# A change to a kernel

A Trainium2 kernel in Tile. Each change is traced through the code before it is run; then its result is given, and at the end why.

## The inputs

From the reference program:

~~~python
D_MODEL = 1024
BATCH = 1
SEQ = 256
DEPTH = 1
CTX_LEN = 256
GRID_W = 64
EXPAND = 2
D_INNER = EXPAND * D_MODEL
D_FOURIER = D_INNER // 4
FOURIER_GROUP = 64
N_FOURIER_GROUPS = D_FOURIER // FOURIER_GROUP
D_SSD = D_INNER - D_FOURIER
SSD_HEAD_DIM = 64
N_SSD_HEADS = D_SSD // SSD_HEAD_DIM
N_BC_GROUPS = 4
HEADS_PER_GROUP = N_SSD_HEADS // N_BC_GROUPS
D_STATE = 128
CONV_K = 3
CONV_CH = D_SSD + 2 * N_BC_GROUPS * D_STATE
CHUNK = 128
D_PROJ = 2 * D_FOURIER + D_SSD + CONV_CH + 2 * N_SSD_HEADS
PROJ_SPLITS = (D_FOURIER, 2 * D_FOURIER, 2 * D_FOURIER + D_SSD, 2 * D_FOURIER + D_SSD + CONV_CH)
EPS = 1e-6
DEPTH_2 = 2
ATTN_BLOCK = 128
ROPE_BASE = 10000.0
RMS_EPS = 1e-6
DIFF_HEADS = 4
DIFF_HEAD_DIM = 64
NA_HEADS = 8
NA_HEAD_DIM = 64
NA_WIN_ROWS_MAX = 8
NA_WIN_COLS = 16
MLA_HEADS = 8
MLA_Q_RANK = 256
MLA_KV_RANK = 128
MLA_NOPE_DIM = 64
MLA_ROPE_DIM = 32
MLA_V_DIM = 64
RET_HEADS = 4
RET_QK_DIM = 64
RET_V_DIM = 128
RET_CHUNK = 128
N_EXPERTS = 16
def setup_inputs(seed=0):
    out = dict(first_inputs(seed))
    for name, value in second_inputs(seed + 1).items():
        if name != "x":
            out[name + "_2"] = value
    return out
def setup_inputs(seed=0):
    import zlib
    import numpy as np
    out = dict(_drawn_inputs(seed))
    spreads = {}
    factors = {'ctx': 7.348,
     'c_ctx': 8.0,
     'norm_w': 2.762,
     'conv_b': 5.532,
     'd_skip': 4.593,
     'ssd_norm_w': 3.82,
     'b_fourier': 8.0,
     'ada_b_2': 3.713,
     'norm_mix_2': 8.0,
     'norm_ffn_2': 7.07,
     'final_norm_2': 2.709,
     'diff_lambda_2': 4.645,
     'diff_subln_2': 8.0,
     'na_rpb_2': 8.0,
     'mla_q_norm_2': 8.0,
     'mla_kv_norm_2': 8.0}
    for name, (base, spread) in spreads.items():
        noise = np.random.default_rng([zlib.crc32(name.encode()), seed]).standard_normal(out[name].shape)
        drawn = base * np.exp(spread * noise) if base else spread * noise
        out[name] = jnp.asarray(drawn.astype(out[name].dtype))
    for name, factor in factors.items():
        out[name] = (out[name] * factor).astype(out[name].dtype)
    return out
~~~

## The kernel

This version passes the check below. Parts that the changes do not touch are left out, as marked.

~~~python
import math
from contextlib import ExitStack
import numpy as np
import concourse.bass as bass
import concourse.tile as tile
from concourse import mybir
from concourse._compat import with_exitstack
import concourse._compat as _compat
def _quiet(msg, *args, **kwargs):
    pass
_compat.warn_once_per_call_stack = _quiet
_compat.log.warn_once_per_call_stack = _quiet
try:
    import concourse.bass as _b
    _b.log.warn_once_per_call_stack = _quiet
except Exception:
    pass
F32 = mybir.dt.float32
F32R = mybir.dt.float32r
AF = mybir.ActivationFunctionType
OP = mybir.AluOpType
AX = mybir.AxisListType
PSUM = bass.MemoryType.PSUM
EPS = 1e-6
NRING = 4
NHI = 4
def _constants():
# ... lines 28 to 32 left out
    iota1 = np.tile(np.arange(1, 33, dtype=f), (128, 1))
# ... lines 34 to 77 left out
    even = np.concatenate([np.tile(c64, (2, 1)), np.tile(s64, (2, 1)), perm, na.reshape(128, 128), flip], 1)
# ... lines 79 to 95 left out
def kernel_body(ctx, tc, A, out, dbg=None):
    nc = tc.nc
    dbg = dbg or {}
    V, S, G, PE = nc.vector, nc.scalar, nc.gpsimd, nc.tensor
    def enter(stack=None, **kw):
        return (stack or ctx).enter_context(tc.tile_pool(**kw))
# ... lines 102 to 106 left out
    PS = {"turn": 0, "stack": ExitStack()}
    def banks(**n):
        PS["stack"].close()
        PS["stack"] = ExitStack()
        PS["turn"] += 1
        PS["pool"] = enter(PS["stack"], name=f"ps{PS['turn']}", bufs=1, space=PSUM, reuse_waits="tile")
        PS["n"] = n
    def ps_(tag):
        return PS["pool"].tile([128, 512], F32, name="ps_" + tag, tag=tag, bufs=PS["n"][tag])
    def psa():
        return ps_("a")
    def psb():
        return ps_("b")
    banks(a=4, b=4)
    def mm(o, l, r, start=True, stop=True, **kw):
        PE.matmul(o, l, r, start=start, stop=stop, **kw)
    flip_eng = [0]
    def evac(o, i):
        flip_eng[0] ^= 1
        if flip_eng[0]:
            S.activation(o, i, AF.Copy)
        else:
            V.tensor_copy(o, i)
    def affine(o, i, scale, shift):
        flip_eng[0] ^= 1
        if flip_eng[0]:
            S.activation(o, i, AF.Identity, bias=shift, scale=scale)
        else:
            V.tensor_scalar(o, i, scale, shift, op0=OP.mult, op1=OP.add)
    def scaled(o, i, scale):
        flip_eng[0] ^= 1
        if flip_eng[0]:
            S.activation(o, i, AF.Copy, scale=scale)
        else:
            V.tensor_scalar(o, i, scale, None, op0=OP.mult)
    def dump(name, ap):
        if name in dbg:
            S.dma_start(dbg[name], ap)
    def bcast(ap, shape):
        return ap.to_broadcast(shape)
    def load_w(src, parts, k0=0, k=8):
        n = sum(m for _, m in parts)
        w = ring.tile([128, 2048], F32, name="w", tag="w")
        wv = w[:, :k * n].rearrange("p (k n) -> p k n", k=k)
        sv = src.rearrange("(k p) n -> p k n", p=128)[:, k0:k0 + k]
        o = 0
        for c0, m in parts:
            nc.sync.dma_start(wv[:, :, o:o + m], sv[:, :, c0:c0 + m])
            o += m
        return wv
    flip_lo = [0]
    hi_tags = ["wi", "wh"]
    def split(wv):
        k, n = wv.shape[1], wv.shape[2]
        hi_tags.append(hi_tags.pop(0))
        t = hring.tile([128, 2, 1024], F32R, name="wh", tag=hi_tags[0])
        hv, lo = (t[:, i, :k * n].rearrange("p (k n) -> p k n", k=k) for i in range(2))
        S.activation(hv, wv, AF.Copy)
        flip_lo[0] = (flip_lo[0] + 1) % 3
        (G if flip_lo[0] == 0 else V).tensor_tensor(lo, wv, hv, op=OP.subtract)
        return hv, lo
    def mm3(o, l, r, start, stop):
        mm(o, l[0], r[0], start, False)
        mm(o, l[0], r[1], False, False)
        mm(o, l[1], r[0], False, stop)
    ALL = slice(None)
    def cut(pair, *idx):
        return [t[idx] for t in pair]
    def products(wv, outs, first=True, last=True):
        k, n = wv.shape[1], wv.shape[2]
        kh = max(1, min(k, 1024 // n))
        for k0 in range(0, k, kh):
            k1 = min(k, k0 + kh)
            part = split(wv[:, k0:k1])
            for o, f in outs:
                for i in range(k0, k1):
                    l, r = f(i, cut(part, ALL, i - k0))
                    mm3(o, l, r, first and i == 0, last and i == k - 1)
            yield
    def now(gen):
        for _ in gen:
            pass
    def as_rows(yT, c0, n, k0=0):
        return lambda k, w: (cut(w, ALL, slice(c0, c0 + 128)), cut(yT, ALL, k0 + k, n if isinstance(n, slice) else slice(0, n)))
    def as_cols(yT, t, k0=0, c=ALL):
        return lambda k, w: (cut(yT, ALL, k0 + k, slice(128 * t, 128 * t + 128)), cut(w, ALL, c))
    kb = pers.tile([128, 672], F32, name="kb")
# ... lines 194 to 196 left out
    ones = pers.tile([128, 128], F32, name="ones")
    misc = pers.tile([128, 5], F32, name="misc")
    mhalf = misc[:, 0:1]
    def tr(o, i):
        n = i.shape[0]
        PE.transpose(o, i, ident[:n, :n])
    def tr_at(o, i):
        n = i.shape[0]
        mm(o, i, ident[:n, :n])
    VC = pers.tile([128, 96], F32, name="VC")
    BC = pers.tile([128, 120], F32, name="BC")
    SC = pers.tile([128, 8, 2, 32], F32, name="SC")
    x = pers.tile([128, 2, 1024], F32, name="x")
    M1 = pers.tile([128, 24, 2], F32, name="M1")
    M2 = [pers.tile([128, 48, 2], F32, name=f"M2_{l}") for l in range(2)]
    MS = pers.tile([128, 5, 8, 2], F32, name="MS")
    def tokens(ap):
        return ap.rearrange("o (t p) d -> p (o t) d", p=128)
    hts = ExitStack()
    htp = enter(hts, name="hTp", bufs=1, side="right", reuse_waits="tile")
    hT = [htp.tile([128, 8, 512], F32R, name=f"hT{i}") for i in range(2)]
    CV = htp.tile([128, 200], F32, name="CV")
    pro = ExitStack()
    pp = enter(pro, name="pro", bufs=1, reuse_waits="tile")
    cx = pp.tile([128, 2, 1024], F32, name="cx")
    v1 = pp.tile([128, 128], F32, name="v1")
    v2 = pp.tile([128, 2, 128], F32, name="v2")
    v4 = pp.tile([128, 128], F32, name="v4")
    v5 = pp.tile([24, 256], F32, name="v5")
    def rows_in(t, r0, ap, eng=G):
        n = ap.shape[0]
        eng.dma_start(t[r0:r0 + n, :], ap)
        return r0 + n
    def conditions(i, names, engs):
        v = pp.tile([16, 128], F32, name=f"v0{i}")
# ... lines 232 to 256 left out
    VCI = {"norm_w": 0}
# ... lines 258 to 290 left out
    def vcol(name, i):
        c = VCI[name] + i
        return VC[:, c:c + 1]
    early = {}
    def ada_early(l, s, slots):
        src = A["ada_w_2"][l].rearrange("(k p) n -> p k n", p=128)
        early[l, s] = []
        for b in range(2):
            pool, tag = slots[b]
            w = pool.tile([128, 2048], F32, name="wm", tag=tag).rearrange("p (k n) -> p k n", k=4)
            nc.sync.dma_start(w, src[:, 4 * b:4 * b + 4, 512 * s:512 * s + 512])
            early[l, s].append(w)
    def in_pairs(j, n=128):
        c = 256 * (j // 2) + j % 2
        return slice(c, c + 2 * n - 1, 2)
    def ada(src, s, pair, cols, bias, between=None, bank=None, ws=None):
# ... lines 307 to 317 left out
        r = rowp.tile([128, 512], F32, name="ra", tag="r")
# ... lines 319 to 324 left out
    def ada1(s, bank=None, between=None):
        ada(w_ada, s, 0, M1, BC[:, 0:24], between, bank)
    def ada2(l, s):
        ada(A["ada_w_2"][l], s, 1, M2[l], BC[:, 24 + 48 * l:72 + 48 * l], ws=early.pop((l, s), None))
    def scale_cols(i, sc, name, off, c=slice(0, 8)):
        n = c.stop - c.start
        o = VCI[name] + off + c.start
        V.scalar_tensor_tensor(MS[:, i, c], sc[:, c], 1.0, bcast(VC[:, o:o + n, None], [128, n, 2]),
                               op0=OP.add, op1=OP.mult)
    def diag(col, h):
        t = rowp.tile([128, 512], F32, name="dg", tag="r")
        G.tensor_tensor(t.rearrange("p (a b) -> p a b", a=4), bcast(ident[:, None, :], [128, 4, 128]),
                        bcast(col[:, 4 * h:4 * h + 4, None], [128, 4, 128]), op=OP.mult)
        return t
    def gate_bcast(o, col, h):
        p = psb()
        mm(p, ones, diag(col, h))
        evac(o, p)
    powed = [None]
    def rstd(ss, n, width, q=None):
        m = sm.tile([128, n], F32, name="ms")
        V.tensor_scalar(m, ss, 1.0 / width, EPS, op0=OP.mult, op1=OP.add)
        if q is None:
            q = sm.tile([128, n], F32, name="rs")
        powed[0] = G.tensor_tensor(q, m, bcast(mhalf, [128, n]), op=OP.pow).ins
        return q
    def normed(o, src, junk=None):
        ss = sm.tile([128, 2, 2], F32, name="ss4")
# ... lines 353 to 364 left out
    def mod_T(xn, dst, i, shift, st):
        for kk in range(4):
# ... lines 367 to 371 left out
            t = rowp.tile([128, 512], F32, name="r", tag="r").rearrange("p (j n) -> p j n", j=2)
# ... lines 373 to 384 left out
        V.tensor_scalar(m, z, 0.0, None, op0=OP.max)
        V.tensor_scalar(u, z, 0.0, None, op0=OP.min)
        V.tensor_tensor(u, u, m, op=OP.subtract)
        S.activation(e, u, AF.Exp)
        V.tensor_scalar(u, e, 1.0, None, op0=OP.add)
        S.activation(l, u, AF.Ln)
        V.tensor_scalar(d, u, -1.0, None, op0=OP.add)
        V.tensor_scalar(g, d, 0.0, None, op0=OP.is_equal)
        V.tensor_tensor(d, d, g, op=OP.add)
        V.reciprocal(d, d)
        V.tensor_tensor(l, l, d, op=OP.mult)
        V.tensor_tensor(l, l, g, op=OP.add)
        V.tensor_tensor(l, l, e, op=OP.mult)
        V.tensor_tensor(m, m, l, op=OP.add)
        return m
    xn = pp.tile([128, 2, 1024], F32, name="xn")
    cn = pp.tile([128, 2, 1024], F32, name="cn")
    hf = pp.tile([128, 8, 512], F32, name="hf")
# ... lines 403 to 407 left out
    after = powed[0]
# ... lines 409 to 414 left out
    def mod_half(i):
        scale_cols(0, M1[:, 8:16, :], "norm_w", 0, slice(4 * i, 4 * i + 4))
        for k in range(4 * i, 4 * i + 4):
            t = rowp.tile([128, 512], F32, name="r", tag="r")
            for st in range(2):
                c = slice(256 * st, 256 * st + 256)
                V.tensor_scalar(t[:, c], hf[:, k, c], MS[:, 0, k, st:st + 1], M1[:, k, st:st + 1], op0=OP.mult, op1=OP.add)
            S.activation(hT[0][:, k], t, AF.Copy)
            (G if k % 2 else V).tensor_tensor(hT[1][:, k], t, hT[0][:, k], op=OP.subtract)
    def chan2(parts, n):
        ps = [psa()[:, 0:n] for j in range(2)]
        return ps, products(load_w(w_in, parts),
                            [(ps[j], as_rows(hT, 128 * j, n)) for j in range(2)])
    mod_half(0)
    started = [chan2([(256 * j, 256)], 256) for j in range(1)]
    for ps, g_ in started:
# ... lines 431 to 447 left out
    hp = sp.tile([128, 2, 48], F32, name="hp")
    dsk = sp.tile([128, 24], F32, name="dsk")
    def bc_rows(src, n):
        return bass.AP(tensor=src.tensor, offset=src.offset, ap=[[0, 128], [1, n]])
# ... lines 452 to 454 left out
    trr = sp.tile([128, 2, 128], F32R, name="trr")
    V.tensor_copy(trr, tri[:, 2:4])
    ah = [sp.tile([128, 2, 48], F32R, name=f"ah{i}") for i in range(2)]
    dt = sp.tile([128, 4, 48], F32, name="dt")
    a = sp.tile([128, 4, 48], F32, name="a")
    ea = sp.tile([128, 6, 48], F32, name="ea")
    ws = sp.tile([128, 3, 48], F32, name="ws")
    def time_steps():
# ... lines 463 to 465 left out
        r = rowp.tile([128, 512], F32, name="r", tag="r")
# ... lines 467 to 470 left out
        w7 = fp_.tile([128, 7, 192], F32, name="w7", tag="uc")
# ... lines 472 to 479 left out
    def decay_sums():
        p = psb()
        def asum(c0, mat, tile_i, d, start=True, stop=True):
            mm(p[:, c0 + 24 * d:c0 + 24 * d + 24], mat, a[:, tile_i, 24 * d:24 * d + 24], start=start, stop=stop)
        for c in range(2):
# ... lines 485 to 500 left out
    def heads(t, g):
        return t.rearrange("p (d g r) -> p d g r", d=2, g=4)[:, :, g, :, None]
    def conv(ps, ch, dst=None):
        acc = wk.tile([128, 512], F32, name="acc", bufs=3)
        has_ctx = dst is None
        n = 512 if has_ctx else 256
        def tap(i, j):
            c = (3 * i + j) * 20 + ch
            return CV[:, c:c + 1]
# ... lines 510 to 531 left out
    def some_ada(n):
        for _ in range(min(n, len(todo))):
            f = todo.pop(0)
            f[0](*f[1:])
    def out_part(yT, k0, nk, first):
        for h in range(2):
            w = load_w(w_out, [(512 * h, 512)], k0=k0, k=nk)
            ps = [psa() for t in range(2)]
            yield from products(w, [(ps[t], as_cols(yT, t)) for t in range(2)])
            for t in range(2):
                d = acc_o[:, t, 512 * h:512 * h + 512]
                if first:
                    evac(d, ps[t])
                else:
                    V.tensor_tensor(d, d, ps[t], op=OP.add)
    fs = ExitStack()
    fp_ = enter(fs, name="b1f", bufs=1, reuse_waits="tile")
    wdt = fp_.tile([128, 8, 48], F32, name="wdt")
    S.dma_start(wdt, w_in.rearrange("(k p) n -> p k n", p=128)[:, :, 5120:5168])
    wdh = fp_.tile([128, 8, 48], F32R, name="wdh")
    S.activation(wdh, wdt, AF.Copy)
    wdl = fp_.tile([128, 8, 48], F32R, name="wdl")
    V.tensor_tensor(wdl, wdt, wdh, op=OP.subtract)
    def fourier():
        kd = fp_.tile([128, 1280], F32, name="kd")
# ... lines 557 to 559 left out
        uT = fp_.tile([128, 4, 256], F32, name="uT")
        zT = fp_.tile([128, 4, 256], F32, name="zT")
# ... lines 562 to 568 left out
        uc = fp_.tile([128, 2, 2, 512], F32, name="uc", tag="uc")
        mT = fp_.tile([128, 4, 256], F32, name="mT")
        xf = [fp_.tile([128, 4, 256], F32R, name=f"xf{i}") for i in range(2)]
# ... lines 572 to 604 left out
    def hd(ap):
        return ap.rearrange("p (r e) -> p r e", e=64)
    def hd2(ap):
        return ap.rearrange("p d (r e) -> p d r e", e=64)
    GA = {}
    def dense_group(g):
        gp = (wa, wb)[g % 2]
        xs = gp.tile([128, 4, 384], F32, name="xs")
        Bt = gp.tile([128, 4, 128], F32, name="Bt")
        bT = gp.tile([128, 256], F32, name="bT")
        cT = gp.tile([128, 256], F32, name="cT")
        zs = gp.tile([128, 2, 384], F32, name="zs")
# ... lines 617 to 631 left out
        ps = psa()[:, 0:256]
        yield from products(load_w(w_in, [(4608 + 128 * g, 128)]), [(ps, as_rows(hT, 0, 256))])
        conv(ps, 16 + g, cT)
        ps = [psa()[:, 0:384] for t in range(2)]
# ... lines 636 to 641 left out
    def decay_group(g):
        for c in range(2):
            parts = []
            for d in range(2):
                hi_tags.append(hi_tags.pop(0))
                t = hring.tile([128, 2, 1024], F32R, name="wh", tag=hi_tags[0])
# ... lines 648 to 664 left out
    def ssd_group(g):
        xs, Bt, bT, cT, zs = GA.pop(g)
        def weighted(src, w):
            t = wk.tile([128, 2, 384], F32, name="w3")
            G.tensor_tensor(hd2(t), src, bcast(w, [128, 2, 6, 64]), op=OP.mult)
            return t
        h0 = GA["wm"].tile([128, 2, 384], F32, name="h0")
        xw = [weighted(bcast(hd(xs[:, 2 + i])[:, None], [128, 2, 6, 64]), heads(ws[:, 1 + i], g)) for i in range(2)]
        cb = GA["wm"].tile([128, 2, 2, 128], F32, name="cb")
        ps = psb()
# ... lines 675 to 679 left out
        def mask(c):
            w = wk.tile([128, 2, 384], F32, name="w3").rearrange("p a (r l) -> p (a r) l", l=128)
            for r in range(6):
                h = 6 * g + r
                S.activation(w[:, r], cb[:, c, 0], AF.Copy, scale=dt[:, c, h:h + 1])
                V.scalar_tensor_tensor(w[:, r], cb[:, c, 1], dt[:, c, 24 + h:25 + h], w[:, r], op0=OP.mult, op1=OP.add)
            V.tensor_tensor(GA["mt"][:, c], GA["mt"][:, c], w, op=OP.mult)
# ... lines 687 to 694 left out
        hs = GA["wm"].tile([128, 2, 384], F32, name="hs")
# ... lines 696 to 703 left out
        gy = GA["wm"].tile([128, 2, 384], F32, name="gy")
        ss = sm.tile([128, 2], F32, name="ssg")
        for c in range(2):
# ... lines 707 to 709 left out
            y = GA["wm"].tile([128, 2, 384], F32, name="y")
# ... lines 711 to 717 left out
            yield
            py = psb()
            for r in range(6):
                mm(py[:, 64 * r:64 * r + 64], GA["mt"][:, c, r], xs[:, c, 64 * r:64 * r + 64])
            V.tensor_tensor(y[:, 0], y[:, 0], py[:, 0:384], op=OP.add)
            V.tensor_tensor(gy[:, c], y[:, 0], zs[:, c], op=OP.mult)
            S.activation(y[:, 1], gy[:, c], AF.Square, accum_out=ss[:, c:c + 1])
# ... lines 725 to 729 left out
        xg = [GA["wm"].tile([128, 3, 256], F32R, name=f"xg{i}") for i in range(2)]
# ... lines 731 to 739 left out
    def out_group(g):
        yield from out_part(GA.pop(g), 4 + 3 * g, 3, False)
# ... lines 742 to 756 left out
    def chain(*gens):
        for g_ in gens:
            yield from g_
    def open_wm():
        fs.close()
        GA["wm"] = enter(b1, name="b1m", bufs=1, reuse_waits="tile")
        GA["mt"] = GA["wm"].tile([128, 2, 6, 128], F32, name="mt")
        yield
# ... lines 765 to 769 left out
    c_n = tcp.tile([128, 2, 1024], F32, name="c_n")
    def ctx_norm():
        nc.sync.dma_start(c_n, tokens(A["ctx_2"]))
        yield
        normed(c_n, c_n, psb)
        yield
    for g in range(3):
        prev = [out_group(g - 1)] if g else []
        more = [ctx_norm()] if g == 1 else []
# ... lines 779 to 791 left out
    def pair8(pool, tag):
        return [pool.tile([128, 8, 256], F32R, name=f"{tag}{i}", tag=f"{tag}{i}") for i in range(2)]
    def even_dense(st, eT, KV, Q, rope=None):
        def chan(i, dst, scale, rot):
            for j2 in range(2):
                ps = [psa()[:, 0:256] for j in range(2)]
                yield from products(load_w(e_in, [(512 * i + 256 * j2, 256)]),
                                    [(ps[j], as_rows(eT, 128 * j, 256)) for j in range(2)])
                for j in range(2):
# ... lines 801 to 805 left out
                    if rot:
# ... lines 807 to 809 left out
                        t = rowp.tile([128, 512], F32, name="tmp", tag="r")
# ... lines 811 to 813 left out
        def tok(i, dst):
            for j in range(2):
                ps = [psa()[:, 0:256] for t in range(2)]
                yield from products(load_w(e_in, [(512 * i + 256 * j, 256)]),
                                    [(ps[t], as_cols(eT, t)) for t in range(2)])
                for t in range(2):
                    evac(dst[:, 512 * t + 256 * j:512 * t + 256 * j + 256], ps[t])
# ... lines 821 to 831 left out
    Qc = e1.tile([128, 8, 256], F32, name="Q", tag="q1")
    KVc = e2.tile([128, 4, 1024], F32, name="KV", tag="kv1")
# ... lines 834 to 838 left out
    xr = bo.tile([128, 2, 1024], F32, name="xr")
    S.dma_start(xr, tokens(A["x"]))
    fnw = bo.tile([128, 1024], F32, name="fnw")
    S.dma_start(fnw, bc_rows(A["final_norm_w"], 1024))
    ss = sm.tile([128, 2], F32, name="ss")
    for h in range(2):
        g1t = bo.tile([128, 512], F32, name="g1t", bufs=2)
# ... lines 846 to 856 left out
    def out_proj(pool, yT, src, col, dst, gts=None):
        for h in range(2 if gts is not None else 0):
            gate_bcast(gts[:, h], col, h)
        for h in range(2):
            if gts is None:
                gt = pool.tile([128, 512], F32, name="gt")
                gate_bcast(gt, col, h)
            else:
                gt = gts[:, h]
            ps = [psa() for t in range(2)]
            for b in range(2):
                w = load_w(src, [(512 * h, 512)], k0=4 * b, k=4)
                yield from products(w, [(ps[t], as_cols(yT, t, 4 * b)) for t in range(2)], b == 0, b == 1)
            for t in range(2):
                d = dst[:, t, 512 * h:512 * h + 512]
                tmp = rowp.tile([128, 512], F32, name="tmp", tag="r")
                V.tensor_tensor(tmp, ps[t], gt, op=OP.mult)
                V.tensor_tensor(d, d, tmp, op=OP.add)
    def softmax_p(wp, ps, n, scale, name, npr=3):
        mx = sm.tile([128, 1], F32, name="mx", bufs=6)
        V.reduce_max(mx, ps[:, :n], axis=AX.X)
        nb = sm.tile([128, 1], F32, name="nb", bufs=6)
        V.tensor_scalar(nb, mx, -scale, None, op0=OP.mult)
        pr = wp.tile([128, 512], F32, name=name, tag="pr", bufs=npr)
        su = sm.tile([128, 1], F32, name="su", bufs=6)
        S.activation(pr[:, :n], ps[:, :n], AF.Exp, bias=nb, scale=scale, accum_out=su)
        return pr, su
    def transposed(wp, pr, nk):
        pt = psb()
        for i in range(nk):
            tr(pt[:, 128 * i:128 * i + 128], pr[:, 128 * i:128 * i + 128])
        o = wp.tile([128, 4, 128], F32, name="prT", bufs=2)
        evac(o[:, :nk], pt[:, :128 * nk].rearrange("p (a b) -> p a b", b=128))
        return o
    def to_T(src, dst, cols=None):
        for kk in range(4):
# ... lines 893 to 897 left out
            hi, lo = (d[:, 2 * kk:2 * kk + 2].rearrange("p a b -> p (a b)") for d in dst)
            c = None if cols is None else cols(2 * kk)
            if c is None:
                S.activation(hi, p, AF.Copy)
                V.tensor_tensor(lo, p, hi, op=OP.subtract)
# ... lines 903 to 905 left out
    RWC = tri[:, 0].rearrange("p (k n) -> p k n", k=8)
    AFF = [BC[:, 32 * s:32 * s + 32].rearrange("p (t e) -> p t e", t=2) for s in range(2)]
    RW = [tri[:, 2].rearrange("p (k n) -> p k n", k=8), RWC]
    def router_rows(l):
        nc.sync.dma_start(RW[l].rearrange("p (m i) n -> p m (i n)", i=2), A["moe_router_2"][l].rearrange("(m p i) n -> p m (i n)", p=128, i=2))
    router_rows(0)
    RWS = {}
    POS = [tri[:, 1, 32 * s:32 * s + 32].rearrange("p (t e) -> p t e", t=2) for s in range(2)]
    RSH = [tri[:, 1, 64 + 16 * s:80 + 16 * s] for s in range(2)]
    def router(l, s):
        t = rowp.tile([128, 512], F32, name="rs_", tag="r")
        G.tensor_tensor(t[:, 0:128].rearrange("p (k n) -> p k n", k=8), RW[l],
                        bcast(M2[l][:, 24:32, s, None], [128, 8, 16]), op=OP.mult)
        V.reduce_sum(t[:, 128:144], t[:, 0:128].rearrange("p (k n) -> p n k", k=8), axis=AX.X)
        p = psb()
        mm(p[:, 0:16], ones, t[:, 128:144])
        V.tensor_copy(RSH[s], p[:, 0:16])
        RWS[s] = RWC if s else RW[l]
        G.tensor_tensor(RWS[s], RW[l], bcast(MS[:, 2 + 2 * l, :, s, None], [128, 8, 16]), op=OP.mult)
    TB = {}
    QS = [misc[:, 1 + 2 * s:3 + 2 * s] for s in range(2)]
    def route(l, s, src, at="a", tag="b", jt="b"):
        TB[s] = tag
        aff, pos = AFF[s], POS[s]
        ss = sm.tile([128, 2, 2], F32, name="ss4")
        lt = ps_(at)
        for kk in range(4):
            xT = rowp.tile([128, 512], F32, name="xT", tag="r")
            p = ps_(TB[s])
            for j in range(2):
                for t in range(2):
# ... lines 937 to 941 left out
            if kk % 2 == 1:
                h = kk // 2
                junk = ps_(jt)
                for t in range(2):
                    S.activation(junk, src[:, t, 512 * h:512 * h + 512], AF.Square, accum_out=ss[:, t, h:h + 1])
# ... lines 947 to 957 left out
        st_ = sm.tile([128, 4], F32, name="st_")
# ... lines 959 to 965 left out
        aT = rowp.tile([128, 512], F32, name="aT", tag="r")[0:16].rearrange("p (a b) -> p a b", a=2)
        p = ps_(TB[s])
        for t in range(2):
            tr(p[:16, 128 * t:128 * t + 128], aff[:, t])
        m8 = sm.tile([16, 8], F32, name="m8")
# ... lines 971 to 975 left out
        sel = sm.tile([128, 2, 16], F32, name="sel", bufs=2)
        p = ps_(TB[s])
        for t in range(2):
            tr(p[:, 16 * t:16 * t + 16], aT[:, 0, 128 * t:128 * t + 128])
        V.tensor_scalar(sel, p[:, 0:32].rearrange("p (t e) -> p t e", t=2), 0.0, None, op0=OP.is_lt)
        p = ps_(TB[s])
        mm(p[:, 0:32], tri[:, 3], sel.rearrange("p t e -> p (t e)"), stop=False)
        mm(p[:, 16:32], ones, sel[:, 0], start=False)
        V.scalar_tensor_tensor(pos, p[:, 0:32].rearrange("p (t e) -> p t e", t=2), 1.0, sel, op0=OP.add, op1=OP.mult)
        yield
    def moe(l, streams, stk):
        ns = len(streams)
        nj = 4 // ns
        W = 32 * ns
        N = 1024 // nj
        mp = enter(stk, name=f"moe{l}", bufs=1, reuse_waits="tile")
        xe = {}
        def inputs(part):
            if ns == 2:
                v = mp.tile([128, 2048], F32, name="xe", tag=("xe0", "xf0", "xe0", "xf1")[part])
            elif part == 0:
                v = mp.tile([128, 1024], F32, name="xe", tag="xe0")
            elif part == 1:
                v = xe["y"][:, 1024:2048]
            else:
                if part == 2:
                    xe["f"] = mp.tile([128, 2048], F32, name="xf", tag="xf0")
                v = xe["f"][:, 1024 * (part - 2):1024 * (part - 1)]
            xe[part] = v.rearrange("p (k e w) -> p k e w", k=8, e=4)
        Ps = {}
        gts = mp.tile([128, 2, 512], F32, name="gts", tag="xe0")
        G2 = SC.rearrange("p a b c -> p (a b c)")[:, 0:N]
        shift = M2[l][:, 24:32, :]
        i_sc = 2 + 2 * l
        def chosen(part, of=tuple(reversed(range(ns)))):
            if part not in xe:
                inputs(part)
                P = mp.tile([128, ns, 2, 4, 32], F32, name="P", tag="P")
                for s in range(ns):
                    Ps[s, part] = P[:, s]
            for s in of:
                P = Ps[s, part]
                for t in range(2):
                    V.tensor_tensor(P[:, t], bcast(iota1[:, None, :], [128, 4, 32]),
                                    bcast(POS[s][:, t, 4 * part:4 * part + 4, None], [128, 4, 32]), op=OP.is_equal)
                    V.tensor_scalar(P[:, t], P[:, t], QS[s][:, t:t + 1], None, op0=OP.mult)
        def gather(s, part, k, ps=None):
            ps = (ps_("g" if ns == 2 else "a")[:, 0:128] if ps is None else ps).rearrange("p (e w) -> p e w", w=32)
            for t in range(2):
                mm(ps, streams[s][:, t, in_pairs(k)], Ps[s, part][:, t], start=t == 0, stop=t == 1)
            affine(xe[part][:, k, :, 32 * s:32 * s + 32], ps, MS[:, i_sc, k, s:s + 1], shift[:, k, s:s + 1])
        def gates(qt):
            p = psa() if ns == 1 else psb()
            for s in range(ns):
                Pg = rowp.tile([128, 512], F32, name="Pg", tag="r")
                for t in range(2):
                    g_ = Pg[:, 128 * t:128 * t + 128].rearrange("p (e w) -> p e w", w=32)
                    e4 = slice(4 * qt, 4 * qt + 4)
                    V.tensor_tensor(g_, bcast(iota1[:, None, :], [128, 4, 32]),
                                    bcast(POS[s][:, t, e4, None], [128, 4, 32]), op=OP.is_equal)
                    G.tensor_tensor(g_, g_, bcast(AFF[s][:, t, e4, None], [128, 4, 32]), op=OP.mult)
                    tr(p[:, 256 * s + 128 * t:256 * s + 128 * t + 128], Pg[:, 128 * t:128 * t + 128])
            PgT = rowp.tile([128, 512], F32, name="PgT", tag="r")
            evac(PgT[:, 0:256 * ns], p[:, 0:256 * ns])
            return PgT
        def gate2():
            p = psb()
            for s in range(ns):
                for h in range(2):
                    dg = diag(M2[l][:, 40:48, s], h)
                    for j in range(nj * h // 2, nj * (h + 1) // 2):
                        o = 32 * (ns * j + s)
                        mm(p[o:o + 32, :N], ones[:, 0:32], dg[:, N * j - 512 * h:N * j - 512 * h + N])
            evac(G2, p[:, :N])
        apart_ = [(mp, "ye")] + [(mp, f"xf{i}") for i in range(2 * ns - 1)]
        slots = {"first": [], "all": []}
        def load_m(src, k0, apart=False):
            if not slots["first"]:
                slots["first"] += slots["all"]
            pool, tag = slots["first"].pop(0)
            w = pool.tile([128, 2048], F32, name="wm", tag=tag).rearrange("p (k n) -> p k n", k=2)
            sv = src.rearrange("(m p i) n -> p m i n", p=128, i=2)[:, k0 // 2]
            if apart:
                for k in range(2):
                    nc.sync.dma_start(w[:, k], sv[:, k])
            else:
                nc.sync.dma_start(w, sv)
            return w
        def ffn(lhs, src, before=None, last=False):
            ps = psa()
            for kk in range(4):
                w = load_m(src, 2 * kk, last and kk == 3)
                for k in range(2):
                    if before and 2 * kk + k + 1 < 8:
                        before(2 * kk + k + 1)
                    for j in range(nj):
                        mm(ps[W * j:W * j + W, :N], lhs(2 * kk + k), w[:, k, N * j:N * j + N],
                           start=kk == 0 and k == 0, stop=kk == 3 and k == 1)
            return ps
        def ahead(tag):
            chosen(0, (1,))
            for k in range(8):
                if k % 4 == 0:
                    p = ps_(tag)
                gather(1, 0, k, p[:, 128 * (k % 4):128 * (k % 4) + 128])
                if k % 2:
                    yield
        def run():
            yes = {}
            if ns == 1:
                acc = [psb() for j in range(4)]
            def work(name, n):
                return rowp.tile([128, 512], F32, name=name, tag="r")[:, :n]
            chosen(0, (0,))
            late = [(s, part, k) for part in ((1, 3, 2) if ns == 2 else (1, 2, 3)) for k in range(8) for s in range(ns)]
            turn = [0.0]
            def first(k):
                if k < 7:
                    gather(0, 0, k + 1)
            def more(_):
                if late and e >= ((0, 1, 4, 3) if ns == 2 else (0, 1, 1, 1))[late[0][1]]:
                    turn[0] += 0.8
                    if turn[0] >= 1.0:
                        turn[0] -= 1.0
                        s, part, k = late.pop(0)
                        if part not in xe:
                            chosen(part)
                        gather(s, part, k)
            gather(0, 0, 0)
            first(0)
            for e in range(16):
                def xk(k):
                    return xe[e // 4][:, k, e % 4]
                hook = more if e else first
                p1 = ffn(xk, A["moe_w1_2"][l, e], hook)
                hid = work("hid", N)
                S.activation(hid, p1[:, :N], AF.Silu)
                p3 = ffn(xk, A["moe_w3_2"][l, e])
                V.tensor_tensor(hid, hid, p3[:, :N], op=OP.mult)
                nblk = N // 128
                pt = psa() if ns == 1 else ps_("t")
                for c in range(nblk):
                    tr(pt[:, 128 * c:128 * c + 128], hid[:, in_pairs(c)])
                hidT = work("hidT", N).rearrange("p (c w) -> p c w", c=nblk)
                evac(hidT, pt[:, :N].rearrange("p (c w) -> p c w", c=nblk))
                py = ffn(lambda K: hidT[:, K % nblk, W * (K // nblk):W * (K // nblk) + W], A["moe_w2_2"][l, e],
                         more, last=e == 15)
                if e == 0:
                    gate2()
                if e == 0 or ns == 2 and e % 4 == 0:
                    xe["y"] = mp.tile([128, 2048], F32, name="ye", tag=("ye", "xf2")[e // 4 % 2])
                    ye = yes[e // 4] = xe["y"].rearrange("p (s n) -> p s n", s=2)
                o = 32 * (e % 4)
                for j in range(nj):
                    for s in range(ns):
                        i = 32 * (ns * j + s)
                        V.tensor_tensor(ye[o:o + 32, s, N * j:N * j + N], py[i:i + 32, :N], G2[i:i + 32, :], op=OP.mult)
                qt = (e + 1) // 4 - 1 if ns == 1 or e > 5 else 0
                if e % 4 < 3 and (ns == 1 or e != 5) or ns == 2 and e == 3:
                    continue
                assert ns == 1 or not late
                PgT = gates(qt)
                for s in reversed(range(ns)):
                    for t in range(2):
                        for h in range(2):
                            ps = acc[2 * t + h] if ns == 1 else psb()
                            mm(ps, PgT[:, 256 * s + 128 * t:256 * s + 128 * t + 128],
                               yes[qt if ns == 2 else 0][:, s, 512 * h:512 * h + 512],
                               start=ns > 1 or e == 3, stop=ns > 1 or e == 15, skip_group_check=ns == 1)
                            if ns > 1 or e == 15:
                                d = streams[s][:, t, 512 * h:512 * h + 512]
                                V.tensor_tensor(d, d, ps, op=OP.add)
            stk.close()
# ... lines 1149 to 1153 left out
    ke = l2.tile([128, 896], F32, name="ke")
# ... lines 1155 to 1158 left out
    lp = rowp.tile([128, 512], F32, name="lp", tag="r")[:, 0:256].rearrange("p (a b) -> p a b", a=4)
# ... lines 1160 to 1162 left out
    lam = l2.tile([128, 4], F32, name="lam")
# ... lines 1164 to 1168 left out
    subl = l1.tile([128, 1], F32, name="subl")
    V.tensor_scalar(subl, vcol("diff_subln_2", 0), 1.0 - lam_init, None, op0=OP.mult)
    xn = l2.tile([128, 2, 1024], F32, name="xn", tag="q0")
# ... lines 1172 to 1174 left out
    KVx = l2.tile([128, 4, 1024], F32, name="KV", tag="kv0")
    Qx = l2.tile([128, 8, 256], F32, name="Q", tag="q0")
    def even_attend(st, Q, Y, nb_t=None):
# ... lines 1178 to 1180 left out
        def scores(kind, ch, qs, bias=None):
            pss = [psa(), psa()]
            hs_ = [slice(64 * c, 64 * c + 64) for c in range(2)]
            for c in range(2 if bias is not None else 0):
                mm(pss[c][:, 0:256], flipm, bias[c], stop=False)
            for i, kv in enumerate(KVs):
                for c in range(2):
                    mm(pss[c][:, 256 * i:256 * i + 256], Q[hs_[c], 4 * kind + ch, qs],
                       kv[hs_[c], kind, 256 * ch:256 * ch + 256], start=i > 0 or bias is None)
            return pss
        def values(o, aT, kind, c):
            for i in range(nk):
                mm(o, aT[:, i], KVs[i // 2][:, 2 + kind, 512 * (i % 2) + c:512 * (i % 2) + c + o.shape[1]],
                   start=i == 0, stop=i == nk - 1)
        for t in range(2):
            qs = slice(128 * t, 128 * t + 128)
            po = psb()
            r0 = sm.tile([128, 4], F32, name="r0")
            for h in range(4):
                pr = [softmax_p(l2, ps, n, 1.0, "pr") for ps in scores(0, h, qs)]
                rc = sm.tile([128, 1], F32, name="rc", bufs=6)
# ... lines 1202 to 1210 left out
            ss = sm.tile([128, 4], F32, name="ss4")
            for h in range(4):
                tmp = rowp.tile([128, 512], F32, name="tmp", tag="r")
# ... lines 1214 to 1217 left out
            su8 = sm.tile([128, 8], F32, name="su8")
            for hh in range(4):
                prs = [softmax_p(l2, ps, n, 1.0, "pr")
                       for ps in scores(1, hh, qs, None if nb_t is None else [nb_t[:, t, 2 * hh + c] for c in range(2)])]
                for c, (pr, su) in enumerate(prs):
                    h = 2 * hh + c
# ... lines 1224 to 1231 left out
    Yc = l1.tile([128, 2, 1024], F32, name="Y")
# ... lines 1233 to 1237 left out
    nb_t = l3.tile([128, 2, 8, 256], F32, name="nb_t")
# ... lines 1239 to 1248 left out
    xc = xcp.tile([128, 2, 1024], F32, name="xc")
    S.dma_start(xc, tokens(A["ctx_2"]))
    Yx = l1.tile([128, 2, 1024], F32, name="Y")
# ... lines 1252 to 1267 left out
    mx = enter(ms, name="mx0", bufs=4, reuse_waits="tile")
    early_slots = [(e1, "E0"), (e1, "E1"), (e1, "q1")] or [(mx, "wx")] * 4
    for i, (_, l_, s_) in enumerate(todo[-held[0]:][:1]):
        ada_early(l_, s_, early_slots[2 * i:2 * i + 2])
    def out_and_route(out, rt, other, rate):
        a_ = 0.0
        for n, _ in enumerate(out):
            a_ += rate
            while a_ >= 1.0:
                next(other, None)
                a_ -= 1.0
            if n in (4, 5):
                next(rt)
        for _ in other:
            pass
# ... lines 1283 to 1309 left out
    on = enter(ons, name="on", bufs=1, reuse_waits="tile")
    xn1 = on.tile([128, 2, 1024], F32, name="xn1", tag="N")
# ... lines 1312 to 1314 left out
    oT = [ohp.tile([128, 8, 512], F32R, name=f"oT{i}") for i in range(2)]
    op_, or_, ol = [enter(ods, name="od" + n, bufs=1, reuse_waits="tile") for n in "arl"]
    o_in = A["odd_w_in_2"].rearrange("o d n -> (o d) n")
    for st, src in ((1, xn1), (0, None)):
        if src is None:
            src = op_.tile([128, 2, 1024], F32, name="xn0", tag="kT")
            normed(src, x)
        mod_T(src, lambda k: cut(oT, ALL, k, slice(256 * st, 256 * st + 256)), 3, M2[1][:, 0:8, :], st)
    ko = ol.tile([128, 552], F32, name="ko")
    S.dma_start(ko, A["k_odd"][:, 0:552])
    cos3, sin3, perm3 = ko[64:96, 0:256], ko[64:96, 256:512], ko[64:96, 512:544]
    exq = ko[:, 544:552].rearrange("p (a t d) -> p a t d", a=2, t=2)
    wu = or_.tile([128, 2560], F32, name="wu", tag="W")
# ... lines 1328 to 1333 left out
    lg = or_.tile([128, 2, 4], F32, name="lg")
    dec = or_.tile([128, 2, 2, 2, 4], F32, name="dec")
    cqT = ol.tile([128, 2, 256], F32, name="cqT")
    ckT = ol.tile([128, 512], F32, name="ckT")
    krT = ol.tile([128, 512], F32, name="krT")
    kr = krT[64:96, :]
    rqT = or_.tile([128, 2, 256], F32, name="rqT")
    rkT = or_.tile([128, 2, 256], F32, name="rkT")
    kw = or_.tile([128, 2, 2, 256], F32, name="kw")
    rv = or_.tile([128, 4, 512], F32, name="rv")
    Y = on.tile([128, 2, 1024], F32, name="Yo", tag="N")
    rg = Y[:, :, 512:1024]
    def decays():
        lt = rowp.tile([128, 512], F32, name="sp8", tag="r")
        lgt = lt[:, 64:72]
        S.dma_start(lgt, bc_rows(A["ret_decay_logit_2"], 8))
        V.tensor_scalar(lgt, lgt, -1.0, None, op0=OP.mult)
        sp8 = softplus(lt[:, 0:48].rearrange("p (a b) -> p a b", a=6), lgt)
        V.tensor_scalar(lg.rearrange("p a b -> p (a b)"), sp8, -1.0, None, op0=OP.mult)
        for h in range(4):
            V.tensor_tensor(dec[:, :, :, :, h].rearrange("p a t d -> p (a t) d"), exq.rearrange("p a t d -> p (a t) d"),
                            bcast(lg[:, None, :, h], [128, 4, 2]), op=OP.mult)
        S.activation(dec, dec, AF.Exp)
        V.tensor_scalar(dec[:, 1], dec[:, 1], 0.125, None, op0=OP.mult)
    decays()
    pl = [psa() for i in range(4)]
    for b in range(2):
        w = load_w(o_in, [(0, 416)], k0=4 * b, k=4)
        now(products(w, [(pl[i][:, (0 if i < 2 else 256):416],
                          as_cols(oT, i, 4 * b, slice(0 if i < 2 else 256, 416))) for i in (2, 3, 0, 1)], b == 0, b == 1))
    def latents():
        pk, pc, pq = psb(), psb(), psb()
        for i in range(4):
            ps = pl[i]
            t = rowp.tile([128, 512], F32, name="lat", tag="r")
            ss = sm.tile([128, 2], F32, name="ss")
# ... lines 1370 to 1393 left out
        tmp = rowp.tile([128, 512], F32, name="tmp", tag="r")
# ... lines 1395 to 1398 left out
    U = {}
    def ups():
        U["kT"] = kT = op_.tile([96, 8, 512], F32, name="kT", tag="kT")
        U["qT"] = qT = op_.tile([96, 8, 256], F32, name="qT")
        U["vm"] = vm = op_.tile([128, 4, 512], F32, name="vm")
        G.tensor_copy(kT[64:96, :, :], bcast(kr[:, None, :], [32, 8, 512]))
        for hh in range(4):
            ps = psa()
            for i in range(2):
                h = 2 * hh + i
# ... lines 1409 to 1415 left out
            tmp = rowp.tile([128, 512], F32, name="tmp", tag="r")
# ... lines 1417 to 1420 left out
        for hh in range(4):
            ps = psa()
            mm(ps, wkv[:, 128 * hh:128 * hh + 128], ckT)
            for i in range(2):
                evac(kT[0:64, 2 * hh + i], ps[64 * i:64 * i + 64])
            yield
        for i in range(4):
            ps = psa()
            mm(ps, ckT[:, 128 * i:128 * i + 128], wkv[:, 512:1024])
            evac(vm[:, i], ps)
            yield
    def ret_dense():
        pq = [psa()[:, 0:256] for j in range(2)]
        yield from products(load_w(o_in, [(416, 256)]), [(pq[j], as_rows(oT, 128 * j, 256)) for j in range(2)])
        for j in range(2):
            evac(rqT[:, j], pq[j])
        w = load_w(o_in, [(672, 256)])
        pq = [psa()[:, 0:256] for j in range(4)]
        yield from products(w, [(pq[j], as_rows(oT, 128 * j, 256)) for j in range(2)]
                            + [(pq[j], as_cols(oT, j)) for j in range(2, 4)])
# ... lines 1441 to 1446 left out
        for c0, dst, n in ((928, rv, 4), (1184, rv, 4), (1440, rg, 2), (1696, rg, 2)):
            h = slice(256, 512) if c0 in (1184, 1696) else slice(0, 256)
            w = load_w(o_in, [(c0, 256)])
            pq = [psa()[:, 0:256] for i in range(n)]
            yield from products(w, [(pq[i], as_cols(oT, i)) for i in range(n)])
            for i in range(n):
# ... lines 1453 to 1461 left out
    def retention():
        rel = rowp.tile([128, 512], F32, name="rel", tag="r")
        nc.sync.dma_start(rel, A["k_odd"][:, 552:1064])
        D = or_.tile([128, 4, 512], F32, name="D", tag="W")
        for h in range(4):
            tmp = rowp.tile([128, 512], F32, name="tmp", tag="r")
# ... lines 1468 to 1471 left out
        sst = rs_.tile([128, 2, 2, 128], F32, name="sst")
        ps = psa()
        for a_ in range(2):
            for d in range(2):
# ... lines 1476 to 1484 left out
        for a_ in range(2):
            pss = [psa(), psa()]
            for j in range(2):
                for par in range(2):
                    o = slice(64 * par, 64 * par + 64)
                    mm(pss[par][:, 256 * j:256 * j + 256], rkT[o, a_, 128 * j:128 * j + 128], rqT[o, a_, :])
            for par in range(2):
# ... lines 1492 to 1494 left out
        for t in range(2):
            qs = slice(128 * t, 128 * t + 128)
            cr = rs_.tile([128, 2, 2, 2, 128], F32, name="cr")
# ... lines 1498 to 1517 left out
            ss = sm.tile([128, 2, 2], F32, name="ss4")
# ... lines 1519 to 1526 left out
    def mla():
        kT, qT, vm = U["kT"], U["qT"], U["vm"]
        scale = 96.0 ** -0.5
        for t in range(2):
            qs = slice(128 * t, 128 * t + 128)
            po = psb()
            su8 = sm.tile([128, 8], F32, name="su8")
# ... lines 1534 to 1572 left out
    fw = fn.tile([128, 1024], F32, name="fw")
    G.dma_start(fw, bc_rows(A["final_norm_2"], 1024))
    o = fn.tile([128, 2, 1024], F32, name="o")
    for t in range(2):
        ss = sm.tile([128, 2], F32, name="ss")
# ... lines 1578 to 1587 left out
_INS = ["x", "c", "ctx", "c_ctx", "norm_w", "w_ada", "b_ada", "w_in", "conv_w", "conv_b", "dt_bias", "a_log",
# ... lines 1589 to 1592 left out
def kernel(**inputs):
# ... lines 1594 to 1599 left out
    for name, arr in feeds.items():
        arrays[f"in_{name}_dram"] = arr
        aps[name] = nc.dram_tensor(f"in_{name}_dram", arr.shape, mybir.dt.from_np(arr.dtype), kind="ExternalInput").ap()
    out = nc.dram_tensor("out_0_dram", (1, 256, 1024), F32, kind="ExternalOutput").ap()
# ... lines 1604 to 1608 left out
~~~

## The check

Each version is built for the chip and then run in the instruction-level simulator with its race detector on. The run must end, and the outputs must be finite and agree with the reference within bounds. A version can fail by a data race, a semaphore race, a deadlock, NaN or inf, wrong values, a read of memory that it has not written, or a refusal by the build. The simulator fills memory that was never written with NaN and refuses most reads of bytes that still belong to an earlier tile. Tile gives a tile its slot at its first write; tiles of one tag take their slots in the order in which the code first writes them, while other ready work may be reordered; a deadlock over slots is found when the kernel is built. The race detector takes semaphore waits and drains, with what follows from them, as order. Queue order serves between TensorE's matmuls and transposes, except in the row-tile case below; on another engine it does not order a compute instruction's write after an earlier compute instruction's read, whatever the distance. It also counts as data races, when nothing orders them, two engines on one PSUM bank and 32-partition quadrant, reads included; two matmuls from different row tiles of one tiling mode into one bank and quadrant; and two Pool instructions in which different Q7 cores both read or both write the same 16 partitions, the cores being counted from each operand's start partition. A wait on an engine's compute instruction covers its earlier compute instructions. Most reads of SBUF or PSUM bytes last written under another tensor's name are refused, padding included.

## Change 1, to the kernel above

~~~diff
--- before.py
+++ after.py
@@ -1024,13 +1024,13 @@
             for t in range(2):
                 mm(ps, streams[s][:, t, in_pairs(k)], Ps[s, part][:, t], start=t == 0, stop=t == 1)
             affine(xe[part][:, k, :, 32 * s:32 * s + 32], ps, MS[:, i_sc, k, s:s + 1], shift[:, k, s:s + 1])
-        def gates(qt):
+        def gates(qt, e=None):
             p = psa() if ns == 1 else psb()
             for s in range(ns):
                 Pg = rowp.tile([128, 512], F32, name="Pg", tag="r")
                 for t in range(2):
                     g_ = Pg[:, 128 * t:128 * t + 128].rearrange("p (e w) -> p e w", w=32)
-                    e4 = slice(4 * qt, 4 * qt + 4)
+                    e4 = slice(4 * qt, 4 * qt + 4) if e is None else slice(e, e + 1)
                     V.tensor_tensor(g_, bcast(iota1[:, None, :], [128, 4, 32]),
                                     bcast(POS[s][:, t, e4, None], [128, 4, 32]), op=OP.is_equal)
                     G.tensor_tensor(g_, g_, bcast(AFF[s][:, t, e4, None], [128, 4, 32]), op=OP.mult)
@@ -1125,26 +1125,45 @@
                 if e == 0 or ns == 2 and e % 4 == 0:
                     xe["y"] = mp.tile([128, 2048], F32, name="ye", tag=("ye", "xf2")[e // 4 % 2])
                     ye = yes[e // 4] = xe["y"].rearrange("p (s n) -> p s n", s=2)
+                if e == 15:
+                    break
                 o = 32 * (e % 4)
                 for j in range(nj):
                     for s in range(ns):
                         i = 32 * (ns * j + s)
                         V.tensor_tensor(ye[o:o + 32, s, N * j:N * j + N], py[i:i + 32, :N], G2[i:i + 32, :], op=OP.mult)
-                qt = (e + 1) // 4 - 1 if ns == 1 or e > 5 else 0
-                if e % 4 < 3 and (ns == 1 or e != 5) or ns == 2 and e == 3:
+                qt = {3: 0, 7: 1, 11: 2, 14: 3}.get(e) if ns == 1 else {5: 0, 7: 1, 11: 2, 14: 3}.get(e)
+                if qt is None:
                     continue
                 assert ns == 1 or not late
+                K = 96 if qt == 3 else 128
                 PgT = gates(qt)
+                if e == 14:
+                    PgE = gates(None, 15)
                 for s in reversed(range(ns)):
                     for t in range(2):
                         for h in range(2):
                             ps = acc[2 * t + h] if ns == 1 else psb()
-                            mm(ps, PgT[:, 256 * s + 128 * t:256 * s + 128 * t + 128],
-                               yes[qt if ns == 2 else 0][:, s, 512 * h:512 * h + 512],
-                               start=ns > 1 or e == 3, stop=ns > 1 or e == 15, skip_group_check=ns == 1)
-                            if ns > 1 or e == 15:
+                            mm(ps, PgT[0:K, 256 * s + 128 * t:256 * s + 128 * t + 128],
+                               yes[qt if ns == 2 else 0][0:K, s, 512 * h:512 * h + 512],
+                               start=ns > 1 or e == 3, stop=ns > 1, skip_group_check=ns == 1)
+                            if ns > 1:
                                 d = streams[s][:, t, 512 * h:512 * h + 512]
                                 V.tensor_tensor(d, d, ps, op=OP.add)
+            y15 = work("y15", N)
+            V.tensor_tensor(y15, py[:, :N], G2, op=OP.mult)
+            for t in range(2):
+                pss = acc[2 * t:2 * t + 2] if ns == 1 else [ps_("bbgg"[i]) for i in range(4)]
+                for s in reversed(range(ns)):
+                    for j in range(nj):
+                        i = 32 * (ns * j + s)
+                        o = pss[j // 2][:, N * (j % 2):N * (j % 2) + N] if ns == 1 else pss[2 * s + j]
+                        mm(o, PgE[i:i + 32, 256 * s + 128 * t:256 * s + 128 * t + 128], y15[i:i + 32],
+                           start=ns > 1, stop=True, skip_group_check=ns == 1, tile_position=(i, 0))
+                for s in reversed(range(ns)):
+                    for h in range(2):
+                        d = streams[s][:, t, 512 * h:512 * h + 512]
+                        V.tensor_tensor(d, d, pss[h if ns == 1 else 2 * s + h], op=OP.add)
             stk.close()
         return run, gts, apart_, slots, ahead
     el1, el2, el3 = ExitStack(), ExitStack(), ExitStack()
~~~

### Trace

1. Hunks in order.
- `gates(qt, e=None)`: with `e` given, `e4` is one column of `POS[s]` and `AFF[s]`, broadcast over the four 32-column blocks. Same `Pg`, `PgT` (tag "r") and bank `p`.
- `if e == 15: break` before the `ye` writes.
- `qt` from a table; quarter 3 moves from e=15 to e=14 with `K = 96`. `PgE = gates(None, 15)` at e=14.
- Quarter matmuls read `PgT[0:K]` and `yes[..][0:K]`. For ns=1 `stop` is always False and the add leaves the loop.
- Tail: `y15` (tag "r", [128, N]), matmuls with 32 contraction rows and `tile_position=(i, 0)` into `acc` (ns=1) or four banks of tags b, b, g, g (ns=2), then adds into `streams`.

2. Schedule. Old ns=1: e=3,7,11,15 gave qt 0,1,2,3. Old ns=2: e=5 gave 0, e=7 gave 1, e=11 gave 2, e=15 gave 3. The new tables keep the first three and move the last to e=14. At e=14 the experts 12, 13, 14 have written `ye` rows `o` = 0, 32, 64, so rows 0:96 are fresh and `[0:K]` with K=96 reads only those. `PgT` rows are 32·(expert in quarter)+slot, so rows 0:96 match. Closed by the slice.

3. Broadcast in `gates(None, 15)`. `POS[s][:, t, 15:16, None]` is [128,1,1], broadcast to [128,4,32]. After `tr`, rows 32b..32b+31 of `PgE` hold expert 15's gated one-hot for every b in 0..3, columns 256s+128t onward. So `PgE[i:i+32, 256s+128t:...]` is right for any i in {0,32,64,96}. All columns read lie in `PgT[:, 0:256*ns]`, which `evac` writes.

4. `y15`. `ffn` writes `ps[W*j:W*j+W, :N]`: ns=1 has W=32, nj=4, N=256; ns=2 has W=64, nj=2, N=512. All 128 partitions of `py` are written, and `evac(G2, p[:, :N])` wrote all 128 of `G2`. Rows i=32(ns·j+s) of `y15` are stream s, output columns N·j onward, the same product as the removed per-block multiply. One PSUM input and one SBUF input on VectorE, both from partition 0. Legal and fully written.

5. Which ns occurs? The calls of `moe` are left out. The printed `oT` loop treats two streams before layer 1, and the code carries both branches with `acc` only for ns=1. The final output uses only `x`, and `ada_early`/`ahead` serve stream 1 in the first layer. Both branches are traced; the forecast takes the ns=1 branch as reached by the last layer, which its dedicated code indicates.

6. Tail, ns=2. For t=0, `pss` = b, b, g, g tiles. s=1: j=0 gives i=32 into `pss[2]`; j=1 gives i=96 into `pss[3]`. s=0: j=0 gives i=0 into `pss[0]`; j=1 gives i=64 into `pss[1]`. Each row tile has its own live PSUM tile, hence its own bank, with `start=True`. The add reads `pss[2*s+h]` with h=j, columns 512h. For t=1 four new tiles reuse slots after the adds release them. This needs tags b and g to have at least two slots each: `pss[0]` and `pss[1]` are both written before either is read on the code order, though the add for `pss[0]` depends only on its own matmul. The `banks(...)` call is left out, so the counts are unseen.

7. Tail, ns=1, t=0. `pss = acc[0:2]`, s=0, N=256.
- j=0: i=0, `acc[0][:, 0:256]`, tile (0,0).
- j=1: i=32, `acc[0][:, 256:512]`, tile (32,0).
- j=2: i=64, `acc[1][:, 0:256]`, tile (64,0).
- j=3: i=96, `acc[1][:, 256:512]`, tile (96,0).
For t=1 the same four go to `acc[2]` and `acc[3]`. Each `acc` tile is [128,512] fp32, 2 KiB per partition, one bank. The stationary operand has 128 columns, so each matmul writes all four quadrants.

8. Are j=0 and j=1 ordered? Both are 32-row by 128-column matmuls, the same tiling mode, from row tiles 0 and 32, into bank `acc[0]`, all quadrants. They are adjacent on TensorE. Their inputs `PgE` and `y15` are ready before j=0, so j=1 has no input wait that falls after j=0 completes. Their output columns are disjoint. No `wait`, drain or other engine's instruction stands between them in the printed loop. The Trainium skill, page "PSUM — Partial Sum Buffer", states that different row tiles may not access the same bank at the same time, that software must synchronise them, and that two such writes into one bank and quadrant raise the collision error. The Trainium skill, page "TensorE: Matmul & The Clock Gate", states that matmuls in distinct row groups run concurrently, starting a few nanoseconds apart. Queue order is all that two TensorE instructions on one tile have here, and the check does not accept it across row tiles. This pair is a data race, and j=2 with j=3 on `acc[1]` repeats it, as do both pairs at t=1.

9. Values in that tail, apart from the race. `start=False` for ns=1. The written bits of each `acc` bank were set over all 512 columns and four quadrants by the e=3 matmul with `start=True`; no other `start` touches those banks while the tiles are live. The tail therefore accumulates. Column j·256 of the stream maps to `acc[2t + j//2]` at offset 256(j%2), which equals h=j//2. The sum over experts 0 to 15 is complete, and the add runs once per (t, h).

10. Tag "r" slots. `PgE` lives from e=14 to the tail. Inside e=14, `PgT` and `PgE` are live together with one `Pg` (ns=1) or two (ns=2, both transposed into `p` before `PgT` is written, each free after its own transposes). During e=15 `PgE`, `hid`, `hidT` overlap; `hid` is released after its transposes, `hidT` after the w2 matmuls, and `y15` is first written after `py` is complete. The peak need is three slots. The `bufs` of `rowp` is in lines left out; a shortage would be a deadlock at build, which the printed lines do not show.

11. PSUM in `gates` at e=14. ns=1: two more `psa()` tiles in turn; the first `p` is released by its `evac`, `py` by the four `ye` multiplies, none of which waits on a later tile. ns=2: `psb()` likewise, freed by `evac` before the quarter matmuls need slots. No cycle arises.

12. The break. At e=15 `e % 4 == 0` is false, so no `ye` is allocated; `py` stays bound for the tail. `late` was already asserted empty from e=5 (ns=2). `last=e == 15` is unchanged. The K=96 matmul starts at partition 0 on both operands, a legal tile position.

13. Weighing. The arithmetic and the coverage of reads hold in steps 2 to 4, 6 and 9. Slot counts for "r", "b" and "g" are unseen and could only fail at build; nothing printed shows a shortage. The fault in step 8 holds on every schedule: two row tiles into one `acc` bank with only queue order between them. The forecast is a data race of the PSUM bank kind in the single-stream tail, first between the j=0 and j=1 matmuls on `acc[0]`.

Verdict before the run: it fails with a data race (chance of passing: 14 in 100).

### Result

The version failed with a data race.

~~~text
PsumBankConflict: PSUM bank conflict (core 0): PE WRITE(ps_b_11354) and the earlier PE WRITE(ps_b_11354) both use PSUM bank 3, partitions 0-31, and nothing orders them: the earlier instruction is PE instruction #7957 and engine PE is only synchronized with PE instructions through #7956. PSUM collision: two Tensor Engine matmuls from different row tiles (stationary operands at SBUF partitions 0 and 32, tiling mode 32x128) write the same PSUM bank quadrant (partitions 0-127 and 0-127) without ordering. The PE array runs different row tiles of one tiling mode concurrently; on trn2 this is NRT error 1004 (PSUM_COLLISION) at 4 or more fp32 columns per matmul and silently wrong sums at 1-2 columns.
Prior Instruction I-13744 :  PE Matmult wait:S[DVE_49]>=1475 out=[dt.float32@ps_b_11354_set:[[512, 128], [1, 256]]] in=[dt.float32@y15_13742_set:[[512, 32], [1, 256]], dt.float32@PgT_13604_set:[[512, 32], [1, 128]]] start_tensor_calc=False stop_tensor_calc=True tile_size=(32, 128) tile_position=(0, 0) 
Current Instruction I-13745 :  PE Matmult out=[dt.float32@ps_b_11354_set+256:[[512, 128], [1, 256]]] in=[dt.float32@y15_13742_set+16384:[[512, 32], [1, 256]], dt.float32@PgT_13604_set+16384:[[512, 32], [1, 128]]] start_tensor_calc=False stop_tensor_calc=True tile_size=(32, 128) tile_position=(32, 0)  update:S[PE_49]+=2
~~~

## Trying a fix

Step 8 of the trace found it: instructions I-13744 and I-13745 are j=0 and j=1 on `acc[0]`, named `ps_b_11354` in bank 3, tiles (0, 0) and (32, 0), columns 0:256 and 256:512. A repair must give each odd row tile its own bank; `acc` keeps the even ones.

~~~diff
--- before.py
+++ after.py
@@ -1154,15 +1154,17 @@
             V.tensor_tensor(y15, py[:, :N], G2, op=OP.mult)
             for t in range(2):
-                pss = acc[2 * t:2 * t + 2] if ns == 1 else [ps_("bbgg"[i]) for i in range(4)]
+                pss = acc[2 * t:2 * t + 2] + [psa(), psa()] if ns == 1 else [ps_("bbgg"[i]) for i in range(4)]
                 for s in reversed(range(ns)):
                     for j in range(nj):
                         i = 32 * (ns * j + s)
-                        o = pss[j // 2][:, N * (j % 2):N * (j % 2) + N] if ns == 1 else pss[2 * s + j]
+                        o = pss[2 * (j % 2) + j // 2][:, 0:N] if ns == 1 else pss[2 * s + j]
                         mm(o, PgE[i:i + 32, 256 * s + 128 * t:256 * s + 128 * t + 128], y15[i:i + 32],
-                           start=ns > 1, stop=True, skip_group_check=ns == 1, tile_position=(i, 0))
+                           start=ns > 1 or j % 2 == 1, stop=True, skip_group_check=ns == 1, tile_position=(i, 0))
                 for s in reversed(range(ns)):
                     for h in range(2):
                         d = streams[s][:, t, 512 * h:512 * h + 512]
                         V.tensor_tensor(d, d, pss[h if ns == 1 else 2 * s + h], op=OP.add)
+                        if ns == 1:
+                            V.tensor_tensor(d[:, N:2 * N], d[:, N:2 * N], pss[2 + h][:, 0:N], op=OP.add)
             stk.close()
         return run, gts, apart_, slots, ahead
~~~

For each t, j=0, 1, 2, 3 now write `acc[2t]`, a first `psa()` tile, `acc[2t+1]` and a second one, so no two row tiles share a live bank. The odd products start fresh in columns 0:256 and are added to columns 256:512 of `d`. The new need is two tiles of tag "a" for each t; the count of slots is left out but likely four. Reuse waits for the vector adds. A read of `acc` columns whose last matmul had `stop=False` is a smaller risk; `route` already does that. Chance of passing: 86 in 100.

The patched version passed the check.

The run confirms that separate banks for the row tiles clear the race and that the values agree; the patched version was not run on a chip. This is a cure. The "must" before the patch is too strong: an order between the two row tiles beyond queue order, such as a semaphore wait, would also meet the rule. The patch gives up only the accumulation of the odd products in `acc`, which now take two `psa()` tiles and two further vector adds for each t. "likely four" guesses at a left-out `banks(...)` call; the passing build shows only that the slots suffice. No other printed place needs mending.

## Why change 1 failed

The deciding rule is in the message and in the Trainium skill, page "PSUM — Partial Sum Buffer", which agree: different row tiles may not write one bank and quadrant at once, disjoint columns notwithstanding. Before the change every matmul into `acc` contracted over all 128 rows, so there was one row tile and queue order served.

A chip would be harmed: at 256 columns per matmul both sources give error 1004 (not run on a chip).

The trace in hindsight. A remark in step 5 is false: the `s` of `ada_early` picks a block of 512 columns of `ada_w_2` (`512 * s:512 * s + 512`), not a stream. Step 10 overcounts: in `gates` the `evac` into `PgE` comes after the transposes that read `Pg`, and `hidT` is likewise first written after the transposes that read `hid`, so neither pair has to be live together. Step 6 likewise asks for too much: two slots each of tags "b" and "g" are not needed against a deadlock, because of the tail's matmuls for one t each add there waits only on the one into its own tile, so even with one slot the next matmul could wait for the add that frees it. The verdict rests on none of these. Step 8 decided it, on the bank map of step 7. Step 5 took the ns=1 branch as reached although the calls of `moe` are left out; the 256-column outputs in the message confirm that. Steps 6 and 10 rested on unseen counts for tags "b", "g" and "r"; the build succeeded, so no slot deadlock arose. The further pairs named in step 8 were not reported; the patched version no longer has them. Of step 9, the patched version keeps the accumulation into `acc` for even j, and its values passed; the odd products no longer accumulate there.

To carry over. When a change adds matmuls in different row tiles, whether `tile_position` names them or only the partitions where the operands start show them, map each output to its PSUM tile and check that no two row tiles of one tiling mode write one bank and quadrant with only queue order between them. Disjoint columns of the bank do not separate them.
